# A change to a kernel

A Trainium2 kernel in Tile. Each change is traced through the code before it is run; then its result is given, and at the end why.

## The inputs

From the reference program:

~~~python
D_MODEL = 1024
BATCH = 1
SEQ = 512
DEPTH = 1
N_RET_HEADS = 8
RET_HEAD_DIM = D_MODEL // N_RET_HEADS
RET_WIDTH = N_RET_HEADS * RET_HEAD_DIM
RET_CHUNK = 128
ROPE_BASE = 10000.0
CONV_WIDTH = D_MODEL
CONV_GROUPS = 8
CONV_K = 3
FFN_HIDDEN = -(-8 * D_MODEL // (3 * 256)) * 256
EPS = 1e-6
N_MOD = 6
IN_SPLITS = [RET_WIDTH, RET_WIDTH, RET_WIDTH, RET_WIDTH,
             CONV_WIDTH, CONV_WIDTH, CONV_WIDTH,
             D_MODEL, D_MODEL]
IN_COLS = sum(IN_SPLITS)
N_DIFF_HEADS = 4
DIFF_HEAD_DIM = 64
DIFF_V_DIM = 2 * DIFF_HEAD_DIM
DIFF_WIDTH = N_DIFF_HEADS * DIFF_V_DIM
N_MLSTM_HEADS = 4
MLSTM_QK_DIM = 64
MLSTM_V_DIM = 128
MLSTM_WIDTH = N_MLSTM_HEADS * MLSTM_V_DIM
MIX_WIDTH = DIFF_WIDTH + MLSTM_WIDTH
CONV_WIDTH_2 = 4
CHUNK = 64
Q_BLOCK = 128
D_FF = 4 * D_MODEL
ROPE_THETA = 10000.0
IN_WIDTH = sum(IN_SIZES)
IN_OFFSETS = tuple(int(o) for o in np.cumsum(IN_SIZES)[:-1])
CONV_CH = 2 * N_MLSTM_HEADS * MLSTM_QK_DIM
_drawn_inputs = setup_inputs
def setup_inputs(seed=0):
    out = dict(first_inputs(seed))
    for name, value in second_inputs(seed + 1).items():
        if name != "x":
            out[name + "_2"] = value
    return out
def setup_inputs(seed=0):
    import zlib
    import numpy as np
    out = dict(_drawn_inputs(seed))
    spreads = {}
    factors = {'norm_mix_g': 8.0,
     'norm_ffn_g': 64.0,
     'conv_b_2': 8.0,
     'b_igate_2': 64.0,
     'lambda_k2_2': 6.128,
     'ret_w_out': 3.312}
    for name, (base, spread) in spreads.items():
        noise = np.random.default_rng([zlib.crc32(name.encode()), seed]).standard_normal(out[name].shape)
        drawn = base * np.exp(spread * noise) if base else spread * noise
        out[name] = __import__('jax').numpy.asarray(drawn.astype(out[name].dtype))
    for name, factor in factors.items():
        out[name] = (out[name] * factor).astype(out[name].dtype)
    return out
~~~

## The kernel

This version passes the check below. Parts that the changes do not touch are left out, as marked.

~~~python
import math
from contextlib import ExitStack
import concourse.bass as bass
import concourse.tile as tile
from concourse import mybir
from concourse._compat import with_exitstack
F32 = mybir.dt.float32
F32R = mybir.dt.float32r
I32 = mybir.dt.int32
AF = mybir.ActivationFunctionType
ALU = mybir.AluOpType
AX = mybir.AxisListType
P = 128
S = 512
D = 1024
KT = 8
NCH = 4
EPS = 1e-6
FF1 = 2816
KF1 = FF1 // P
FF2 = 4096
KF2 = FF2 // P
F_SPLIT = 16
W0 = 7
U_SPLIT = 10
DL = dict(
    rp=9.0, ro=6.0, rz=7.0, n1=2.2, n2=1.6, f1=2.5, f2=3.0, f3=2.0, g1=5.0, g2=1.5, g3=15.0, mb=5.0, mp=7.0, mz=9.0,
    d1=4.0, d2=2.0, d3=5.0, d4=5.0, d5=6.0, h1=4.0, h2=2.0, lanes=2, pool=0,
)
BUFS = dict(a=50, b=16, r=4)
TAGS = {n: "b" for n in (
    "dm rp0 rp1 rp2 rq0 rq1 rq2 roc rz ry md0 md1 md2 mp0 mp1 mp2 msq mnz mnt de dsq dp0 dp1 dp2 doc dnz scA scB "
    "s2q s3q s4q saq sbq r3s").split()}
TAGS.update({n: "r" for n in "qa qs ka ks dqa dqs dka dks cc u t0 modt mu mt fs ut xsq".split()})
PBUFS = dict(ps=4, pb=4)
PTAGS = {n: "pb" for n in (
    "cs xt rs0 rs1 rs2 rot ro rzt s2s s3s s4s sas sbs rfb rab r2b r3b r4b gb gg ge gm mb ms0 ms1 ms2 mo0 mo1 mzt "
    "ds dt dot do dzt yb ya").split()}
LAM_INIT = 0.8 - 0.6 * math.exp(-0.3 * 0)
AW = 520
V_NMG, V_NFG, V_FNG, V_PRE, V_POST, V_MLP = 0, 8, 16, 24, 32, 40
V_CW = 48
V_ADB = 72
V_CW2 = 120
V_CB2 = 136
V_DN = 140
V_MN = 141
V_N = 145
R_LAM, R_BI, R_BF = 0, 256, 260
R_N = 264
M_SHM, M_SCM, M_GTM, M_SHF, M_SCF, M_GTF = 0, 8, 16, 24, 32, 40
ADA_ORDER = [s for k in range(KT) for s in (M_SHM + k, M_SCM + k)] + [M_GTM + k for k in range(KT)]
ADA_ORDER += [s for k in range(KT) for s in (M_SHF + k, M_SCF + k)] + [M_GTF + k for k in range(KT)]
def _units():
    u = [("w0", k, W0 * P) for k in range(KT)]
    n = 0
    def main(count):
        nonlocal n
        u.extend(("ws", n + i, 1024) for i in range(count))
        n += count
    main(18 + 4 * 8 - 1 + 8 * 4 + 8)
    main(2 * KF1 + KF1)
    main(4)
    u.extend(("wm", i, 1040) for i in range(4))
    main(8 + 4 + 4 + 8 + 32 + 32)
    return u, n
@with_exitstack
def two_blocks_kernel(ctx: ExitStack, tc: tile.TileContext, args: dict, out: bass.AP, taps=None):
    nc = tc.nc
    taps = taps or {}
    const = ctx.enter_context(tc.tile_pool(name="const", bufs=1))
    pr = ctx.enter_context(tc.tile_pool(name="raw", bufs=6))
    pw = ctx.enter_context(tc.tile_pool(name="w", bufs=4))
    pa = ctx.enter_context(tc.tile_pool(name="a", bufs=1))
    pt = ctx.enter_context(tc.tile_pool(name="t", bufs=2))
    pp = ctx.enter_context(tc.tile_pool(name="ps", bufs=4, space=bass.MemoryType.PSUM))
    def A(name, dt=F32, w=S, tag=None):
        tag = tag or TAGS.get(name, "a")
        return pa.tile([P, AW], dt, tag=tag, name=name, bufs=BUFS[tag])[:, 0:w]
    def AR(name, w=S, tag=None):
        tag = tag or TAGS.get(name, "a")
        return A(name + "h", F32R, w, tag), A(name + "l", F32R, w, tag)
    def PS(name, tag=None):
        tag = tag or PTAGS.get(name, "ps")
        return pp.tile([P, S], F32, tag=tag, name=name, bufs=PBUFS[tag])
    def tap(name, ap):
        if name in taps:
            nc.sync.dma_start(out=taps[name], in_=ap)
    clock = [0.0]
    tasks = []
    def cost(n, passes=1):
        clock[0] += passes * max(n / 2.4 + 2.5, 107.0) / 1000.0
    def spawn(gen, delay=0.0):
        tasks.append([clock[0] + delay, gen])
        return tasks[-1]
    def advance(t):
        try:
            t[0] = clock[0] + next(t[1])
        except StopIteration:
            tasks.remove(t)
    def tick():
        for t in tasks:
            if t[0] <= clock[0]:
                advance(t)
                return
    waiting = []
    def queue(gen):
        def run():
            yield from gen
            lanes[0] -= 1
            start()
        waiting.append(run())
        start()
    lanes = [0]
    def start():
        while waiting and lanes[0] < DL["lanes"]:
            lanes[0] += 1
            spawn(waiting.pop(0))
    def finish(*which):
        while True:
            left = [t for t in tasks if not which or t in which]
            if not left:
                return
            t = min(left, key=lambda t: t[0])
            clock[0] = max(clock[0], t[0])
            advance(t)
    def mm3(o, a, b, first, last):
        cost(b[0].free_size(), 3)
        nc.tensor.matmul(o, a[0], b[0], start=first, stop=False)
        nc.tensor.matmul(o, a[0], b[1], start=False, stop=False)
        nc.tensor.matmul(o, a[1], b[0], start=False, stop=last)
    def split_hi(dst, src, scale=None, bias=None):
        kw = {}
        if scale is not None:
            kw["scale"] = scale
        if bias is not None:
            kw["bias"] = bias
        nc.scalar.activation(out=dst[0], in_=src, func=AF.Identity if kw else AF.Copy, **kw)
    def split_lo(dst, src, scale=None, bias=None, eng=None):
        if scale is None and bias is None:
            (eng or nc.vector).tensor_tensor(out=dst[1], in0=src, in1=dst[0], op=ALU.subtract)
        else:
            assert scale is None or bias is None
            nc.vector.scalar_tensor_tensor(
                out=dst[1], in0=src, scalar=bias if scale is None else scale, in1=dst[0],
                op0=ALU.add if scale is None else ALU.mult, op1=ALU.subtract,
            )
    def split(dst, src, scale=None, bias=None):
        split_hi(dst, src, scale, bias)
        split_lo(dst, src, scale, bias)
    units, _ = _units()
    raws, parts = {}, {}
    state = {"raw": 0, "hi": 0, "lo": 0, "next": 0, "ahead": 0, "pool": 0}
    SPLIT_AHEAD = 3
    def emit_raw(upto):
        while state["raw"] < min(upto, len(units)):
            i = state["raw"]
            name, idx, w = units[i]
            raws[i] = pr.tile([P, 1040], F32, tag="raw", name="raw")[:, 0:w]
            nc.sync.dma_start(out=raws[i], in_=args[name][idx])
            state["raw"] += 1
    def emit_hi(upto):
        while state["hi"] < min(upto, len(units)):
            i = state["hi"]
            emit_raw(i + 1)
            w = units[i][2]
            hi = pw.tile([P, 1040], F32R, tag="wh", name="wh")[:, 0:w]
            lo = pw.tile([P, 1040], F32R, tag="wl", name="wl")[:, 0:w]
            parts[i] = (hi, lo)
            split_hi(parts[i], raws[i])
            state["hi"] += 1
    def emit_lo(upto):
        while state["lo"] < min(upto, len(units)):
            i = state["lo"]
            emit_hi(i + 1)
            pool = state["pool"] and i % state["pool"] == 0
            split_lo(parts[i], raws.pop(i), eng=nc.gpsimd if pool else nc.vector)
            state["lo"] += 1
    def wnext(a, b, held=0):
        n = state["next"]
        state["next"] += 1
        ahead = state["ahead"]
        emit_hi(n + 1 + max(ahead - held, 0))
        emit_lo(n + max(ahead - max(held, 1) + 1, 1))
        hi, lo = parts.pop(n)
        return hi.rearrange("p (a b) -> p a b", a=a), lo.rearrange("p (a b) -> p a b", a=a)
    def proj_fm(o, act):
        h, l = wnext(KT, P)
        for k in range(KT):
            mm3(o, (h[:, k, :], l[:, k, :]), act[k], k == 0, k == KT - 1)
            tick()
    crow = pr.tile([P, 1040], F32, tag="raw", name="crow")[0:1, 0:D]
    nc.sync.dma_start(out=crow, in_=args["c"])
    vec = const.tile([P, V_N], F32, name="vec")
    nc.sync.dma_start(out=vec, in_=args["vec"])
    ident = const.tile([P, P], F32, name="ident")
    nc.sync.dma_start(out=ident, in_=args["ident"])
    ones = const.tile([P, P], F32, name="ones")
    nc.gpsimd.memset(ones, 1.0)
    mhalf = const.tile([P, 16], F32, name="mhalf")
    nc.gpsimd.memset(mhalf, -0.5)
    halfpi = const.tile([P, 1], F32, name="halfpi")
    nc.gpsimd.memset(halfpi, math.pi / 2)
    mod = const.tile([P, 48], F32, name="mod")
    gm = const.tile([P, 48], F32, name="gm")
    def small(name, w, dt=F32):
        return pt.tile([P, 8], dt, tag=name, name=name)[:, 0:w]
    def rstd(name, ssum, w, n=D):
        v = small(name + "v", w)
        nc.vector.tensor_scalar(out=v, in0=ssum, scalar1=1.0 / n, scalar2=EPS, op0=ALU.mult, op1=ALU.add)
        r = small(name + "r", w)
        nc.gpsimd.tensor_tensor(out=r, in0=v, in1=mhalf[:, 0:w], op=ALU.pow)
        return r
    ALL = slice(0, S)
    HALF = (slice(0, 256), slice(256, 512))
    class SumSq:
        def __init__(self, name, eng):
            self.name, self.eng, self.acc, self.last = name, eng, None, None
        def add(self, m, src, sl=ALL, scale=None):
            kw = {} if scale is None else {"scale": scale}
            q = {0: self.acc, KT - 1: self.last}.get(m)
            if q is None:
                q = A(self.name + "q")
                if m == 0:
                    self.acc = q
                elif m == KT - 1:
                    self.last = q
            nc.scalar.activation(out=q[:, sl], in_=src, func=AF.Square, **kw)
            if 0 < m < KT - 1:
                self.eng.tensor_tensor(out=self.acc[:, sl], in0=self.acc[:, sl], in1=q[:, sl], op=ALU.add)
        def done(self, chunks=range(NCH)):
            ps = PS(self.name + "s")
            for i, j in enumerate(chunks):
                c = slice(j * P, (j + 1) * P)
                nc.tensor.matmul(ps[:, i : i + 1], self.acc[:, c], ones[:, 0:1], start=True, stop=False)
                nc.tensor.matmul(ps[:, i : i + 1], self.last[:, c], ones[:, 0:1], start=False, stop=True)
                cost(1, 4)
            return ps[:, 0 : len(chunks)]
    def bcast_ps(name, r, n=NCH):
        ps = PS(name + "b")
        for j in range(n):
            nc.tensor.matmul(ps[:, j * P : (j + 1) * P], r[:, j : j + 1].to_broadcast([P, P]), ident, start=True, stop=True)
            cost(P, 2)
        return ps[:, 0 : n * P]
    def bcast(name, r):
        b = A(name + "b")
        nc.scalar.activation(out=b, in_=bcast_ps(name, r), func=AF.Copy)
        return b
    nc.scalar.activation(out=crow, in_=crow, func=AF.Silu)
    onesr = const.tile([1, P], F32R, name="onesr")
    nc.scalar.activation(out=onesr, in_=ones[0:1, :], func=AF.Copy)
    crs = [(A("ch", F32R)[0:1], A("cl", F32R)[0:1]) for _ in range(2)]
    cs = pr.tile([P, 1040], F32, tag="raw", name="cs")[:, 0:D]
    for j in range(2):
        split(crs[j], crow[:, j * S : (j + 1) * S])
        ps = PS("cs")
        for i in range(2):
            nc.tensor.matmul(ps, onesr, crs[j][i], start=i == 0, stop=i == 1)
        nc.scalar.activation(out=cs[:, j * S : (j + 1) * S], in_=ps, func=AF.Copy)
    ada_state = {"n": 0}
    def ada(count):
        for _ in range(count):
# ... lines 263 to 266 left out
            t = pr.tile([P, 1040], F32, tag="raw", name="adaw")[:, 0:D]
# ... lines 268 to 284 left out
    def part(t, sl):
        return tuple(x[:, sl] for x in t)
    ada(2)
    xtm = [[A("xtm"), A("xtm")] for j in range(NCH)]
# ... lines 289 to 291 left out
    def lagged(n, first, second, lag=2):
        for i in range(n + lag):
            if i < n:
                first(i)
            if i >= lag:
                second(i - lag)
    xsq = A("xsq")
    xr_ = [None] * NCH
    def chunk_rstd(j):
        s2 = small("xs2", 2)
        for g in range(2):
            nc.scalar.activation(out=xsq, in_=xtm[j][g], func=AF.Square, accum_out=s2[:, g : g + 1])
        s1 = small("xs1", 1)
        nc.vector.tensor_tensor(out=s1, in0=s2[:, 0:1], in1=s2[:, 1:2], op=ALU.add)
        xr_[j] = rstd("r1", s1, 1)
    def chunk_scale(j):
        for g in range(2):
            nc.vector.tensor_scalar(out=xtm[j][g], in0=xtm[j][g], scalar1=xr_[j], scalar2=None, op0=ALU.mult)
    def x_transposed(k):
        xt = PS("xt")
        for j in range(NCH):
            nc.tensor.transpose(xt[:, j * P : (j + 1) * P], xtm[j][k // 4][:, (k % 4) * P : (k % 4 + 1) * P], ident)
        return xt
    acc0 = [PS("acc", "ps" if i < 4 else "pb") for i in range(W0)]
    h = [AR("h") for k in range(KT)]
    with tc.manual_schedule(engines={mybir.EngineType.DVE, mybir.EngineType.Activation, mybir.EngineType.Pool}):
        lagged(NCH, chunk_rstd, chunk_scale, 1)
        xt = x_transposed(0)
        for k in range(KT):
# ... lines 321 to 329 left out
            for i in range(W0):
                mm3(acc0[i], (wh[:, i, :], wl[:, i, :]), h[k], k == 0, k == KT - 1)
                if i == 3 and k + 1 < KT:
                    xt = x_transposed(k + 1)
            if k + 1 < KT:
                ada(2)
    del xtm
    state["ahead"] = SPLIT_AHEAD
    freq = const.tile([P, 1], F32, name="freq")
    nc.sync.dma_start(out=freq, in_=args["freq"])
    posi = A("posi", I32)
    nc.sync.dma_start(out=posi, in_=args["pos"].broadcast_to([P, S]))
    rowv = const.tile([P, R_N], F32, name="rowv")
    nc.sync.dma_start(out=rowv, in_=args["rowv"].broadcast_to([P, R_N]))
    cv = []
    def conv_out(m, c_ps, u_ps, b_ps):
# ... lines 346 to 355 left out
        nc.vector.tensor_tensor(out=t0, in0=b_ps, in1=t0, op=ALU.mult)
        cv.append(t0)
    for m in range(2):
        conv_out(m, *acc0[3 * m : 3 * m + 3])
    sg0 = A("sg0")
    nc.scalar.activation(out=sg0, in_=acc0[6], func=AF.Silu)
    for m in range(2, KT):
        ps = []
        for i in range(3):
            p_ = PS("cvp")
            proj_fm(p_, h)
            ps.append(p_)
            ada(1)
        conv_out(m, *ps)
    posf = A("posf")
    nc.vector.tensor_copy(posf, posi)
# ... lines 372 to 389 left out
    def rope_pair(name, src, cos, sin, blk):
        a = A(name + "a")
        nc.vector.tensor_tensor(out=a, in0=src, in1=cos, op=ALU.mult)
        sw = A(name + "s")
        for p0 in range(0, P, 2 * blk):
            nc.scalar.activation(out=sw[p0 : p0 + blk], in_=src[p0 + blk : p0 + 2 * blk], func=AF.Copy)
            nc.scalar.activation(out=sw[p0 + blk : p0 + 2 * blk], in_=src[p0 : p0 + blk], func=AF.Copy)
        nc.vector.tensor_tensor(out=sw, in0=sw, in1=sin, op=ALU.mult)
        nc.vector.tensor_tensor(out=a, in0=a, in1=sw, op=ALU.add)
        o = AR(name)
        split(o, a)
        return o
    def proj_tm(act, e, n=256):
        w = [wnext(4, n, i) for i in range(2)]
        for j in range(NCH):
            for k in range(KT):
                wh, wl = w[k // 4]
                a = tuple(t[:, j * P : (j + 1) * P] for t in act[k])
                mm3(e[j], a, (wh[:, k % 4, :], wl[:, k % 4, :]), k == 0, k == KT - 1)
                if k % 2:
                    tick()
    yret = [None] * KT
    def scores_t(name, q, k):
        b0, b1, b2 = PS(name + "0"), PS(name + "1"), PS(name + "2")
        view = {0: b0, 1: b1[:, 0:384], 3: b1[:, 384:512], 2: b2[:, 0:256]}
        for n in (0, 1, 3, 2):
            kc = tuple(t[:, n * P : (n + 1) * P] for t in k)
            qc = tuple(t[:, n * P : S] for t in q)
            mm3(view[n], kc, qc, True, True)
        return view
    def transposed(name, z):
        zt = PS(name)
        for i in range(NCH):
            nc.tensor.transpose(zt[:, i * P : (i + 1) * P], z[:, i * P : (i + 1) * P], ident)
            cost(P)
        return zt
    def retention(hd, q, k, v, sg):
        dm = A("dm")
        nc.sync.dma_start(out=dm, in_=args["dmask"][:, hd, :])
        sc = scores_t("rs", q, k)
        t0, t1, t2 = A("rp0"), A("rp1"), A("rp2", w=256)
        tv = {0: t0, 1: t1[:, 0:384], 3: t1[:, 384:512], 2: t2}
        p0, p1, p2 = AR("rq0"), AR("rq1"), AR("rq2", w=256)
        for n, dst, src in ((0, p0, t0), (1, None, None), (3, p1, t1), (2, p2, t2)):
            nc.vector.tensor_tensor(out=tv[n], in0=sc[n], in1=dm[:, 0 : S - n * P], op=ALU.mult)
            if dst is not None:
                split(dst, src)
        pv = {0: p0, 1: tuple(t[:, 0:384] for t in p1), 3: tuple(t[:, 384:512] for t in p1), 2: p2}
        yield DL["rp"]
        ot = PS("rot")
        for n in range(NCH):
            mm3(ot[:, n * P : S], v[n], pv[n], n == 0, n == NCH - 1)
        oc = A("roc")
        nc.scalar.activation(out=oc, in_=ot, func=AF.Copy)
        yield DL["ro"]
        o = transposed("ro", oc)
        st = pt.tile([P, NCH, 6], F32, tag="st", name="st")
        mv = pt.tile([P, NCH, 2], F32, tag="mv", name="mv")
# ... lines 448 to 452 left out
        for i in range(NCH):
# ... lines 454 to 456 left out
            )
        yield DL["rz"]
        zt = transposed("rzt", z)
        y = A("ry")
# ... lines 461 to 463 left out
    def v_out(e2):
        vt = []
        for b in e2:
            t = AR("v")
            split(t, b)
            vt.append(t)
        return [
            [tuple(t[:, (n % 2) * 256 + hd * P : (n % 2) * 256 + (hd + 1) * P] for t in vt[n // 2]) for n in range(NCH)]
            for hd in range(2)
        ]
    v = None
    state["pool"] = DL["pool"]
    for hd in range(8):
        qk = []
        for nm in ("q", "k"):
            p_ = PS("qk")
            proj_fm(p_, h)
            qk.append(rope_pair(nm, p_, cos1, sin1, 64))
            ada(1)
        if hd % 2 == 0:
# ... lines 484 to 486 left out
        if hd:
            p_ = PS("gr")
            proj_fm(p_, h)
            sg = A("sg")
            nc.scalar.activation(out=sg, in_=p_, func=AF.Silu)
# ... lines 492 to 496 left out
    def merge_b(m):
        t = []
        for _ in range(2):
            p_ = PS("g")
            proj_fm(p_, h)
            s_ = A("sgm")
            nc.scalar.activation(out=s_, in_=p_, func=AF.Sigmoid)
            t.append(s_)
        yb = PS("yb")
        proj_fm(yb, cv)
        nc.vector.tensor_tensor(out=t[1], in0=yb, in1=t[1], op=ALU.mult)
        gates[m] = t
    def merge_a(m):
        ya = PS("ya")
        proj_fm(ya, yret)
        t = gates.pop(m)
        nc.vector.tensor_tensor(out=t[0], in0=ya, in1=t[0], op=ALU.mult)
        nc.vector.tensor_tensor(out=t[0], in0=t[0], in1=t[1], op=ALU.add)
        merged[m] = AR("mg", tag="b" if 2 * m + 2 <= BUFS["b"] - 2 else "a")
        split(merged[m], t[0])
    state["pool"] = 0
    for m in range(KT):
        t = AR("cv")
# ... lines 520 to 522 left out
    merge_b(1)
    finish()
    ada(48)
    for m in range(2, KT):
# ... lines 527 to 530 left out
    def halves_last(acts, lastk, n_m, evac, ssq, chain):
        w = [wnext(KT, P, i) for i in range(2)]
        for hf in range(2):
            b = PS("hl")
            for i in range(2):
                o = b[:, i * 256 : (i + 1) * 256]
                for n, k in enumerate(lastk):
                    mm3(o, (w[i][0][:, k, :], w[i][1][:, k, :]), part(acts[k], HALF[hf]), n == 0, n == KT - 1)
                    tick()
                evac(6 + i, o, HALF[hf])
            spawn(chain(hf))
    def norm_chain(name, ssq, then):
        def chain(hf):
            yield DL["n1"]
            s_ = ssq.done(range(2 * hf, 2 * hf + 2))
            r = rstd(name, s_, 2)
            yield DL["n2"]
            then(hf, bcast_ps(name, r, 2), r)
        return chain
    def first_tiles(outs, acts):
        w = [wnext(KT, P, i) for i in range(len(outs))]
        for hf in range(2):
            while tasks and len(tasks) > 1 - hf:
                finish(tasks[0])
            for k in range(KT):
                for o, (wh, wl) in zip(outs, w):
                    mm3(o[:, HALF[hf]], (wh[:, k, :], wl[:, k, :]), part(acts[k], HALF[hf]), k == 0, k == KT - 1)
                tick()
    ss = SumSq("s2", nc.gpsimd)
    x1 = []
    for m in range(KT):
        xr = A("xr")
        nc.sync.dma_start(out=xr, in_=args["xT"][:, m, :])
        x1.append(xr)
    def mix_evac(m, p_, sl):
        nc.vector.scalar_tensor_tensor(
            out=x1[m][:, sl], in0=p_, scalar=mod[:, M_GTM + m : M_GTM + m + 1], in1=x1[m][:, sl],
            op0=ALU.mult, op1=ALU.add,
        )
        ss.add(m, x1[m][:, sl], sl)
    for m in range(KT - 2):
        p_ = PS("mo")
        proj_fm(p_, merged)
        mix_evac(m, p_, ALL)
    h = [AR("h2") for _ in range(KT)]
# ... lines 576 to 578 left out
        def scaled(k):
            t[k] = A("modt", w=256)
            nc.vector.scalar_tensor_tensor(
                out=t[k], in0=x1[k][:, sl], scalar=gm[:, M_SCF + k : M_SCF + k + 1], in1=rb, op0=ALU.mult, op1=ALU.mult
            )
            split_hi(part(h[k], sl), t[k], bias=mod[:, M_SHF + k : M_SHF + k + 1])
        def low(k):
            split_lo(part(h[k], sl), t[k], bias=mod[:, M_SHF + k : M_SHF + k + 1])
            t[k] = None
# ... lines 588 to 591 left out
    def ftag(i):
        return "b" if i < BUFS["b"] - 2 else "a"
    def ffn_out(m, pg, pu):
        t = A("fs", tag="r" if m < F_SPLIT else ftag(F_SPLIT + m))
        nc.scalar.activation(out=t, in_=pg, func=AF.Silu)
        nc.vector.tensor_tensor(out=t, in0=pu, in1=t, op=ALU.mult)
        if m < F_SPLIT:
            o = AR("f", tag=ftag(2 * m))
            split(o, t)
            f.append(o)
        else:
            f.append(t)
    ps = [PS("fg"), PS("fu"), PS("fg")]
    first_tiles(ps, h)
    ffn_out(0, ps[0], ps[1])
    for m in range(1, KF1):
        pg = ps[2]
        if m > 1:
            pg = PS("fg")
            proj_fm(pg, h)
        pu = PS("fu")
        proj_fm(pu, h)
        ffn_out(m, pg, pu)
    del h
    g12 = const.tile([P, KT], F32, name="g12")
# ... lines 617 to 620 left out
    for m in range(KT):
        p_ = PS("dn")
        for k in range(KF1):
# ... lines 624 to 626 left out
            if m == 0 and k + 4 < KF1 and k + 4 >= F_SPLIT:
                t = f[k + 4]
                f[k + 4] = AR("f")
                split(f[k + 4], t)
            mm3(p_, (w[0][:, i % 8, :], w[1][:, i % 8, :]), f[k], k == 0, k == KF1 - 1)
        nc.vector.scalar_tensor_tensor(
            out=x1[m], in0=p_, scalar=mod[:, M_GTF + m : M_GTF + m + 1], in1=x1[m], op0=ALU.mult, op1=ALU.add
        )
        hh = AR("h3")
        split(hh, x1[m], scale=g12[:, m : m + 1])
        h.append(hh)
        ssa.add(m, x1[m])
        ssb.add(m, x1[m], scale=vec[:, V_FNG + m : V_FNG + m + 1])
    del f
    rtm = const.tile([P, NCH], F32, name="rtm")
    cos2, sin2 = A("cos2"), A("sin2")
    nc.sync.dma_start(out=cos2, in_=args["cos2"])
    nc.sync.dma_start(out=sin2, in_=args["sin2"])
    nrm = {}
    def factors():
        yield DL["f1"]
        sa_, sb_ = ssa.done(), ssb.done()
        ra = rstd("ra", sa_, NCH)
        rsq = small("rsq", NCH)
        nc.vector.tensor_tensor(out=rsq, in0=ra, in1=ra, op=ALU.mult)
        nc.vector.tensor_tensor(out=rsq, in0=rsq, in1=sb_, op=ALU.mult)
        rbn = rstd("rb", rsq, NCH)
        nc.vector.tensor_tensor(out=rtm, in0=ra, in1=rbn, op=ALU.mult)
        yield DL["f2"]
        nrm["rf"] = bcast("rf", rtm)
        yield 1.0
        rab = bcast_ps("ra", ra)
        for t in (cos2, sin2):
            nc.vector.tensor_tensor(out=t, in0=t, in1=nrm["rf"], op=ALU.mult)
        for m in range(KT):
            yield DL["f3"]
            nc.vector.scalar_tensor_tensor(
                out=x1[m], in0=x1[m], scalar=vec[:, V_FNG + m : V_FNG + m + 1], in1=rab, op0=ALU.mult, op1=ALU.mult
            )
    fac = spawn(factors())
    mqk = []
    def mqk_evac(m, p_):
        u = A("mu", w=S + 3)
        nc.gpsimd.memset(u[:, 0:3], 0.0)
        nc.vector.tensor_tensor(out=u[:, 3 : S + 3], in0=p_, in1=nrm["rf"], op=ALU.mult)
        wv = [vec[:, V_CW2 + 4 * t + m : V_CW2 + 4 * t + m + 1] for t in range(4)]
        t0 = A("mt")
        nc.vector.tensor_scalar(
            out=t0, in0=u[:, 0:S], scalar1=wv[0], scalar2=vec[:, V_CB2 + m : V_CB2 + m + 1], op0=ALU.mult, op1=ALU.add
        )
        for t in range(1, 4):
            nc.vector.scalar_tensor_tensor(out=t0, in0=u[:, t : S + t], scalar=wv[t], in1=t0, op0=ALU.mult, op1=ALU.add)
        nc.scalar.activation(out=t0, in_=t0, func=AF.Silu)
        o = AR("mqk")
        split(o, t0)
        mqk.append(o)
    ps = []
    state["pool"] = DL["pool"]
    for m in range(4):
        p_ = PS("mqk")
        proj_fm(p_, h)
        ps.append(p_)
        if m:
            if "rf" not in nrm:
                finish(fac)
            for i in range(len(mqk), m + 1):
                mqk_evac(i, ps[i])
    mvt = [(A("mvh", F32R, AW), A("mvl", F32R)) for _ in range(NCH)]
    gate = const.tile([P, 2, NCH, 4], F32, name="gate")
    for g in range(2):
        vb = [PS("mv", "pb" if g else "ps") for _ in range(NCH)]
        proj_tm(h, [b[:, 0:260] for b in vb], n=260)
        for j in range(NCH):
            r = rtm[:, j : j + 1]
            hi = mvt[j][0].rearrange("p (h e) -> p h e", h=4)[:, 2 * g : 2 * g + 2, :]
            lo = mvt[j][1].rearrange("p (h e) -> p h e", h=4)[:, 2 * g : 2 * g + 2, :]
            nc.vector.scalar_tensor_tensor(
                out=gate[:, g, j, :], in0=vb[j][:, 256:260], scalar=r, in1=rowv[:, R_BI + 4 * g : R_BI + 4 * g + 4],
                op0=ALU.mult, op1=ALU.add,
            )
            split((hi[:, :, 0:P], lo), vb[j][:, 0:256].rearrange("p (h e) -> p h e", h=2), scale=r)
            nc.scalar.activation(
                out=hi[:, :, P : P + 2], in_=ones[:, 0:4].rearrange("p (h e) -> p h e", h=2), func=AF.Copy
            )
    def g16(name):
        return const.tile([P, 16], F32, name=name)
    gi = gate[:, 0].rearrange("p a b -> p (a b)")
    gf = gate[:, 1].rearrange("p a b -> p (a b)")
    gb = const.tile([P, 32], F32, name="gb")
    gem = g16("gem")
    gbias = const.tile([P, NCH, NCH, 4], F32, name="gbias")
    mneg = A("mneg")[0:4]
    def gate_chain():
        ga, gz, gs, gq, gl = (g16(n) for n in ("ga", "gz", "gs", "gq", "gl"))
        nc.vector.scalar_tensor_tensor(out=ga, in0=gf, scalar=-1.0, in1=gf, op0=ALU.mult, op1=ALU.max)
        nc.scalar.activation(out=gz, in_=ga, func=AF.Exp, scale=-1.0)
        nc.vector.tensor_scalar(out=gq, in0=gz, scalar1=2.0, scalar2=None, op0=ALU.add)
        nc.vector.reciprocal(out=gq, in_=gq)
        nc.vector.tensor_tensor(out=gs, in0=gz, in1=gq, op=ALU.mult)
        nc.vector.tensor_tensor(out=gq, in0=gs, in1=gs, op=ALU.mult)
        nc.vector.tensor_scalar(out=gl, in0=gq, scalar1=2.0 / 17, scalar2=2.0 / 15, op0=ALU.mult, op1=ALU.add)
        for n in (13, 11, 9, 7, 5, 3, 1):
            nc.vector.tensor_tensor(out=gl, in0=gl, in1=gq, op=ALU.mult)
            nc.vector.tensor_scalar(out=gl, in0=gl, scalar1=2.0 / n, scalar2=None, op0=ALU.add)
        nc.vector.tensor_tensor(out=gl, in0=gl, in1=gs, op=ALU.mult)
        nc.vector.tensor_scalar(out=ga, in0=gf, scalar1=0.0, scalar2=None, op0=ALU.min)
        nc.vector.tensor_tensor(out=gl, in0=ga, in1=gl, op=ALU.subtract)
        tri = const.tile([P, P], F32, name="tri")
        nc.gpsimd.affine_select(
            out=tri, in_=ones, pattern=[[1, P]], compare_op=ALU.is_ge, fill=0.0, base=0, channel_multiplier=-1
        )
        yield DL["g1"]
        bps = PS("gb")
        nc.tensor.matmul(bps[:, 0:16], tri, gl, start=True, stop=True)
        nc.tensor.matmul(bps[:, 16:32], ones, gl, start=True, stop=True)
        gps = PS("gg")
        for J in range(NCH):
            nc.tensor.matmul(gps[0:4, J : J + 1], gl[:, 4 * J : 4 * J + 4], ones[:, 0:1], start=True, stop=True)
        cost(P, 8)
        nc.vector.tensor_copy(gb, bps[:, 0:32])
        ge = g16("ge")
        nc.vector.tensor_tensor(out=ge, in0=gi, in1=gb[:, 0:16], op=ALU.subtract)
        gg = const.tile([4, NCH], F32, name="gg")
        nc.vector.tensor_copy(gg, gps[0:4, 0:NCH])
        yield DL["g2"]
        eps_ = PS("ge")
        for J in range(NCH):
            nc.tensor.transpose(eps_[0:4, J * P : (J + 1) * P], ge[:, 4 * J : 4 * J + 4], ident)
            cost(P)
        sA, sB = A("scA")[0:4], A("scB")[0:4]
        nc.vector.tensor_copy(sA, eps_[0:4, :])
        step = 1
        while step < P:
            a3 = sA.rearrange("p (j c) -> p j c", j=NCH)
            b3 = sB.rearrange("p (j c) -> p j c", j=NCH)
            nc.vector.tensor_copy(b3[:, :, 0:step], a3[:, :, 0:step])
            nc.vector.tensor_tensor(out=b3[:, :, step:P], in0=a3[:, :, step:P], in1=a3[:, :, 0 : P - step], op=ALU.max)
            sA, sB = sB, sA
            step *= 2
        carry = const.tile([4, NCH], F32, name="carry")
        nc.vector.memset(carry, 0.0)
        for J in range(NCH):
            c = slice(J * P, (J + 1) * P)
            nc.vector.tensor_scalar(out=sB[:, c], in0=sA[:, c], scalar1=carry[:, J : J + 1], scalar2=None, op0=ALU.max)
            if J + 1 < NCH:
                nc.vector.tensor_tensor(
                    out=carry[:, J + 1 : J + 2], in0=sB[:, (J + 1) * P - 1 : (J + 1) * P], in1=gg[:, J : J + 1], op=ALU.add
                )
        nc.vector.tensor_scalar(out=mneg, in0=sB, scalar1=-1.0, scalar2=None, op0=ALU.mult)
        split(mn, mneg)
        for K in range(NCH):
            nc.vector.tensor_copy(gbias[:, K, K, :], ge[:, 4 * K : 4 * K + 4])
            for J in range(K + 1, NCH):
                nc.vector.tensor_tensor(
                    out=gbias[:, K, J, :], in0=gbias[:, K, J - 1, :], in1=gb[:, 16 + 4 * (J - 1) : 16 + 4 * J], op=ALU.add
                )
        yield DL["g3"]
        mps = PS("gm")
        for J in range(NCH):
            nc.tensor.transpose(mps[:, 4 * J : 4 * J + 4], mneg[:, J * P : (J + 1) * P], ident[0:4, 0:4])
            cost(P)
        nc.vector.tensor_tensor(out=gem, in0=mps[:, 0:16], in1=gb[:, 0:16], op=ALU.subtract)
        nc.scalar.activation(out=gem, in_=gem, func=AF.Exp)
    mn = (A("mnh", F32R)[0:4], A("mnl", F32R)[0:4])
    sel = A("sel", F32R)[0:4]
    nc.scalar.activation(
        out=sel.rearrange("p (a b) -> p a b", a=4), in_=ident[0:4, 0:4].unsqueeze(2).to_broadcast([4, 4, P]), func=AF.Copy
    )
    gated = spawn(gate_chain())
    omix = [None] * KT
    def head_norm(name, o, ssq, inv=None):
        if inv is not None:
            t = small(name + "t", NCH)
            nc.vector.tensor_tensor(out=t, in0=inv, in1=inv, op=ALU.mult)
            nc.vector.tensor_tensor(out=t, in0=t, in1=ssq, op=ALU.mult)
            ssq = t
        r = rstd(name, ssq, NCH, n=P)
        if inv is not None:
            nc.vector.tensor_tensor(out=r, in0=r, in1=inv, op=ALU.mult)
        z = A(name + "z")
        for i in range(NCH):
            nc.vector.tensor_scalar(
                out=z[:, i * P : (i + 1) * P], in0=o[i], scalar1=r[:, i : i + 1], scalar2=None, op0=ALU.mult
            )
        return z
    mz = [None] * 4
    def mlstm(hd):
        q = tuple(t[(hd % 2) * 64 : (hd % 2) * 64 + 64] for t in mqk[hd // 2])
        k = tuple(t[(hd % 2) * 64 : (hd % 2) * 64 + 64] for t in mqk[2 + hd // 2])
        while gated in tasks:
            yield 0.5
        mb = PS("mb")
        for i in range(2):
            nc.tensor.matmul(mb, sel[:, hd * P : (hd + 1) * P], mn[i], start=i == 0, stop=i == 1)
        cost(S, 2)
        d0, d1, d2 = A("md0"), A("md1"), A("md2", w=256)
        dv = {0: d0, 1: d1[:, 0:384], 3: d1[:, 384:512], 2: d2}
        for K in (0, 1, 3, 2):
            for J in range(K, NCH):
                nc.scalar.activation(
                    out=dv[K][:, (J - K) * P : (J - K + 1) * P], in_=mb[:, J * P : (J + 1) * P], func=AF.Exp,
                    bias=gbias[:, K, J, hd : hd + 1],
                )
            nc.gpsimd.affine_select(
                out=dv[K][:, 0:P], in_=dv[K][:, 0:P], pattern=[[1, P]], compare_op=ALU.is_ge, fill=0.0, base=0,
                channel_multiplier=-1,
            )
        yield DL["mb"]
        sc = scores_t("ms", q, k)
        p0, p1, p2 = AR("mp0"), AR("mp1"), AR("mp2", w=256)
        for K, dst, src in ((0, p0, d0), (1, None, None), (3, p1, d1), (2, p2, d2)):
            nc.vector.scalar_tensor_tensor(
                out=dv[K], in0=sc[K], scalar=64.0**-0.5, in1=dv[K], op0=ALU.mult, op1=ALU.mult
            )
            if dst is not None:
                split(dst, src)
        pv = {0: p0, 1: tuple(t[:, 0:384] for t in p1), 3: tuple(t[:, 384:512] for t in p1), 2: p2}
        yield DL["mp"]
        ob = [PS("mo0"), PS("mo1")]
        o = [ob[i // 2][:, (i % 2) * 256 : (i % 2) * 256 + 130] for i in range(NCH)]
        den = small("mden", NCH)
        ssq = small("mssq", NCH)
        for i in range(NCH):
            for n in range(i + 1):
                a = tuple(t[:, (i - n) * P : (i - n + 1) * P] for t in pv[n])
                vh = mvt[n][0][:, hd * 130 : hd * 130 + 130]
                vl = mvt[n][1][:, hd * P : (hd + 1) * P]
                nc.tensor.matmul(o[i], a[0], vh, start=n == 0, stop=False)
                nc.tensor.matmul(o[i][:, 0:P], a[0], vl, start=False, stop=False)
                nc.tensor.matmul(o[i], a[1], vh, start=False, stop=n == i)
                cost(P, 3)
        sq = A("msq")
        dcp = small("mdc", NCH)
        for i in range(NCH):
            nc.scalar.activation(
                out=sq[:, i * P : (i + 1) * P], in_=o[i][:, 0:P], func=AF.Square, accum_out=ssq[:, i : i + 1]
            )
            nc.vector.tensor_copy(dcp[:, i : i + 1], o[i][:, P : P + 1])
        nc.vector.scalar_tensor_tensor(out=den, in0=dcp, scalar=-1.0, in1=dcp, op0=ALU.mult, op1=ALU.max)
        nc.vector.tensor_tensor(
            out=den, in0=den, in1=gem.rearrange("p (j h) -> p j h", h=4)[:, :, hd], op=ALU.max
        )
        inv = small("minv", NCH)
        nc.vector.reciprocal(out=inv, in_=den)
        z = head_norm("mn", [t[:, 0:P] for t in o], ssq, inv)
        yield DL["mz"]
        mz[hd] = A("mz")
        nc.scalar.activation(
            out=mz[hd], in_=transposed("mzt", z), func=AF.Identity, scale=vec[:, V_MN + hd : V_MN + hd + 1]
        )
    lam = const.tile([P, 4], F32, name="lam")
    lscr = const.tile([P, 64], F32, name="lscr")
    for i in range(2):
        nc.vector.tensor_tensor_reduce(
            out=lscr, in0=rowv[:, R_LAM + 128 * i : R_LAM + 128 * i + 64],
            in1=rowv[:, R_LAM + 128 * i + 64 : R_LAM + 128 * i + 128], scale=1.0, scalar=0.0,
            op0=ALU.mult, op1=ALU.add, accum_out=lam[:, i : i + 1],
        )
    tc.keep_in_program_order(nc.scalar.activation(out=lam[:, 0:2], in_=lam[:, 0:2], func=AF.Exp))
    nc.vector.tensor_tensor(out=lam[:, 2:3], in0=lam[:, 1:2], in1=lam[:, 0:1], op=ALU.subtract)
    nc.vector.tensor_scalar(out=lam[:, 2:3], in0=lam[:, 2:3], scalar1=LAM_INIT, scalar2=None, op0=ALU.subtract)
    nlam = lam[:, 2:3]
    dng = const.tile([P, 1], F32, name="dng")
    nc.vector.tensor_scalar(out=dng, in0=vec[:, V_DN : V_DN + 1], scalar1=1.0 - LAM_INIT, scalar2=None, op0=ALU.mult)
    cmask = const.tile([P, P], F32, name="cmask")
    nc.gpsimd.memset(cmask, 0.0)
    nc.gpsimd.affine_select(
        out=cmask, in_=cmask, pattern=[[-1, P]], compare_op=ALU.is_ge, fill=-1e30, base=0, channel_multiplier=1
    )
    def diff(hd, q, k, v):
        ssq = small("dssq", NCH)
        sq = A("dsq")
        es = {}
        def probs(i):
            n = (i + 1) * P
            e = []
            mx = small("dmx", 2)
            nb = small("dnb", 2)
            l = small("dl", 2)
            for cpt in range(2):
                rows = slice(cpt * 64, cpt * 64 + 64)
                sc = PS("ds")
                mm3(
                    sc[:, 0:n], tuple(t[rows, i * P : n] for t in q), tuple(t[rows, 0:n] for t in k), True, True
                )
                nc.vector.tensor_tensor(out=sc[:, i * P : n], in0=sc[:, i * P : n], in1=cmask, op=ALU.add)
                nc.vector.reduce_max(out=mx[:, cpt : cpt + 1], in_=sc[:, 0:n], axis=AX.X)
                nc.vector.tensor_scalar(
                    out=nb[:, cpt : cpt + 1], in0=mx[:, cpt : cpt + 1], scalar1=-0.125, scalar2=None, op0=ALU.mult
                )
                t = A("de", w=n)
                nc.scalar.activation(
                    out=t, in_=sc[:, 0:n], func=AF.Exp, scale=0.125, bias=nb[:, cpt : cpt + 1],
                    accum_out=l[:, cpt : cpt + 1],
                )
                e.append(t)
            nc.vector.reciprocal(out=l, in_=l)
            nc.vector.tensor_tensor(out=l[:, 1:2], in0=l[:, 1:2], in1=nlam, op=ALU.mult)
            nc.vector.tensor_scalar(out=e[0], in0=e[0], scalar1=l[:, 0:1], scalar2=None, op0=ALU.mult)
            nc.vector.scalar_tensor_tensor(
                out=e[0], in0=e[1], scalar=l[:, 1:2], in1=e[0], op0=ALU.mult, op1=ALU.add
            )
            es[i] = e[0]
        p0, p1, p2 = AR("dp0"), AR("dp1"), AR("dp2", w=256)
        pv = {0: p0, 1: tuple(t[:, 0:384] for t in p1), 3: tuple(t[:, 384:512] for t in p1), 2: p2}
        probs(0)
        for i in range(NCH):
            yield DL["d1"]
            if i + 1 < NCH:
                probs(i + 1)
            yield DL["d2"]
            tp = PS("dt")
            for j in range(i + 1):
                nc.tensor.transpose(tp[:, j * P : (j + 1) * P], es[i][:, j * P : (j + 1) * P], ident)
                cost(P)
            for j in range(i + 1):
                split(part(pv[j], slice((i - j) * P, (i - j + 1) * P)), tp[:, j * P : (j + 1) * P])
        yield DL["d3"]
        ot = PS("dot")
        for n in range(NCH):
            mm3(ot[:, n * P : S], v[n], pv[n], n == 0, n == NCH - 1)
        oc = A("doc")
        nc.scalar.activation(out=oc, in_=ot, func=AF.Copy)
        yield DL["d4"]
        o = transposed("do", oc)
        for i in range(NCH):
            nc.scalar.activation(
                out=sq[:, i * P : (i + 1) * P], in_=o[:, i * P : (i + 1) * P], func=AF.Square,
                accum_out=ssq[:, i : i + 1],
            )
        z = head_norm("dn", [o[:, i * P : (i + 1) * P] for i in range(NCH)], ssq)
        yield DL["d5"]
        omix[hd] = AR("om")
        split(omix[hd], transposed("dzt", z), scale=dng)
    dv = []
    def dqk_proj():
        res = []
        for nm in ("dq", "dk"):
            p_ = PS(nm)
            proj_fm(p_, h)
            res.append(rope_pair(nm, p_, cos2, sin2, 32))
        return res
    def dv_proj():
# ... lines 970 to 972 left out
        for b in range(2):
            t = AR("dvt")
            for c in range(2):
                cs_ = slice(c * 256, (c + 1) * 256)
                split(tuple(x[:, cs_] for x in t), vb[b][:, cs_], scale=rtm[:, 2 * b + c : 2 * b + c + 1])
            vt.append(t)
        for hd in range(2):
            dv.append(
                [tuple(t[:, (n % 2) * 256 + hd * P : (n % 2) * 256 + (hd + 1) * P] for t in vt[n // 2]) for n in range(NCH)]
            )
    for hd in range(4):
# ... lines 984 to 994 left out
    for hd in range(4):
        p_ = PS("mo")
        proj_fm(p_, h)
        t = A("mos")
        nc.vector.tensor_tensor(out=t, in0=p_, in1=nrm["rf"], op=ALU.mult)
        nc.scalar.activation(out=t, in_=t, func=AF.Sigmoid)
        mo.append(t)
    del h
    finish()
    for hd in range(4):
        nc.vector.tensor_tensor(out=mo[hd], in0=mo[hd], in1=mz[hd], op=ALU.mult)
        omix[4 + hd] = AR("om")
        split(omix[4 + hd], mo[hd])
    state["pool"] = 0
    ss = SumSq("s3", nc.gpsimd)
    ss4 = SumSq("s4", nc.gpsimd)
    mixed = [A("mix") for m in range(KT)]
    def wo_evac(m, p_, sl):
        nc.scalar.activation(out=mixed[m][:, sl], in_=p_, func=AF.Identity, scale=vec[:, V_POST + m : V_POST + m + 1])
        ss.add(m, p_, sl)
    for m in range(KT - 2):
        p_ = PS("wo")
        proj_fm(p_, omix)
        wo_evac(m, p_, ALL)
    x2 = mixed
# ... lines 1020 to 1025 left out
        def first(m):
            nc.gpsimd.tensor_tensor(out=mixed[m][:, sl], in0=mixed[m][:, sl], in1=rs, op=ALU.mult)
            nc.vector.tensor_tensor(out=mixed[m][:, sl], in0=mixed[m][:, sl], in1=x1[m][:, sl], op=ALU.add)
            split_hi(part(h[m], sl), x2[m][:, sl], scale=vec[:, V_MLP + m : V_MLP + m + 1])
# ... lines 1030 to 1037 left out
    def r4_chain():
        yield DL["h1"]
        s_ = ss4.done()
        r = rstd("r4", s_, NCH)
        yield DL["h2"]
        nc.scalar.activation(out=r4b, in_=bcast_ps("r4", r), func=AF.Copy)
    x2t = [[None, None] for _ in range(NCH)]
    def x2_transpose(j, g):
        tp = PS("xt")
        for i in range(4):
            nc.tensor.transpose(tp[:, i * P : (i + 1) * P], x2[4 * g + i][:, j * P : (j + 1) * P], ident)
            cost(P)
        t = A("x2t")
        nc.scalar.activation(out=t, in_=tp, func=AF.Copy)
        x2t[j][g] = t
    u = []
    def up_evac(m, p_):
        t = A("ut", tag="r" if m < U_SPLIT else "a")
        nc.vector.tensor_tensor(out=t, in0=p_, in1=r4b, op=ALU.mult)
        nc.vector.scalar_tensor_tensor(out=t, in0=t, scalar=0.0, in1=t, op0=ALU.max, op1=ALU.mult)
        if m < U_SPLIT:
            o = AR("u", tag=ftag(2 * m))
            split(o, t)
            u.append(o)
        else:
            u.append(t)
    first = [PS("up") for _ in range(3)]
    first_tiles(first, h)
    r4t = spawn(r4_chain())
    p_ = PS("up")
    proj_fm(p_, h)
    first.append(p_)
    finish(r4t)
    for m in range(4):
        up_evac(m, first[m])
    for m in range(4, KF2):
        p_ = PS("up")
        proj_fm(p_, h)
        up_evac(m, p_)
        if m < 12:
# ... lines 1078 to 1082 left out
    for j in range(2):
        nc.sync.dma_start(out=g5[j], in_=args["g5"][:, j * S : (j + 1) * S].broadcast_to([P, S]))
    acc = [[PS("d2", "ps" if j < 2 else "pb") for _ in range(2)] for j in range(NCH)]
    def down(j, k, uk, w):
        for g in range(2):
            mm3(
                acc[j][g], tuple(t[:, j * P : (j + 1) * P] for t in uk),
                tuple(t[:, g * S : (g + 1) * S] for t in w), k == 0, k == KF2 - 1,
            )
    TAIL = 3
    tail = []
    for k in range(KF2):
# ... lines 1095 to 1101 left out
        wh, wl = wnext(1, D, max(k - (KF2 - TAIL), 0))
# ... lines 1103 to 1106 left out
        else:
            tail.append((k, uk, w))
    for j in range(NCH):
        for k, uk, w in tail:
# ... lines 1111 to 1125 left out
def _f32(v):
    import numpy as np
    return np.float32(v)
_OUT = ((S, D), "float32")
def _arrays(inputs):
    import numpy as np
    g = {n: np.asarray(a) for n, a in inputs.items()}
    def col(a, n):
        return a.reshape(n, P).T
    def fm(w, m):
        kt = w.shape[0] // P
        return w.reshape(kt, P, -1)[:, :, m * P : (m + 1) * P].transpose(1, 0, 2).reshape(P, kt * P)
    def tm(w, c0):
        t = w[:, c0 : c0 + 256].reshape(KT, P, 256)
        return [t[4 * i : 4 * i + 4].transpose(1, 0, 2).reshape(P, 1024) for i in range(2)]
# ... lines 1141 to 1149 left out
    tiles = [t for m in range(2) for t in (c0 + m, u0 + m, b0 + m)] + [g0]
# ... lines 1151 to 1172 left out
    def dqk(m):
        return [fm(w_in2, m), fm(w_in2, 4 + m)]
# ... lines 1175 to 1208 left out
    out["cos2"] = np.tile(np.cos(ang), (4, 1)).astype(f32)
    out["sin2"] = np.tile(np.concatenate([-np.sin(ang), np.sin(ang)]), (2, 1)).astype(f32)
    out["ident"] = np.eye(P, dtype=f32)
    return {n: np.ascontiguousarray(a) for n, a in out.items()}
def kernel(**inputs):
# ... lines 1214 to 1218 left out
    args = {
        n: nc.dram_tensor(f"in_{n}", a.shape, mybir.dt.from_np(a.dtype), kind="ExternalInput").ap()
        for n, a in arrays.items()
    }
    out = nc.dram_tensor("out_0_dram", _OUT[0], mybir.dt.from_np(np.dtype(_OUT[1])), kind="ExternalOutput").ap()
# ... lines 1224 to 1228 left out
~~~

## The check

Each version is built for the chip and then run in the instruction-level simulator with its race detector on. The run must end, and the outputs must be finite and agree with the reference within bounds. A version can fail by a data race, a semaphore race, a deadlock, NaN or inf, wrong values, a read of memory that it has not written, or a refusal by the build. The simulator fills memory that was never written with NaN and refuses most reads of bytes that still belong to an earlier tile. Tile gives a tile its slot at its first write; tiles of one tag take their slots in the order in which the code first writes them, while other ready work may be reordered; a deadlock over slots is found when the kernel is built.

## Change 1, to the kernel above

~~~diff
--- before.py
+++ after.py
@@ -27,7 +27,7 @@
     rp=9.0, ro=6.0, rz=7.0, n1=2.2, n2=1.6, f1=2.5, f2=3.0, f3=2.0, g1=5.0, g2=1.5, g3=15.0, mb=5.0, mp=7.0, mz=9.0,
     d1=4.0, d2=2.0, d3=5.0, d4=5.0, d5=6.0, h1=4.0, h2=2.0, lanes=2, pool=0,
 )
-BUFS = dict(a=50, b=16, r=4)
+BUFS = dict(a=50, b=14, r=6)
 TAGS = {n: "b" for n in (
     "dm rp0 rp1 rp2 rq0 rq1 rq2 roc rz ry md0 md1 md2 mp0 mp1 mp2 msq mnz mnt de dsq dp0 dp1 dp2 doc dnz scA scB "
     "s2q s3q s4q saq sbq r3s").split()}
~~~

### Trace

1. Hunk, `BUFS = dict(a=50, b=14, r=6)`. Tag `b` loses two slots, `r` gains two, and `a` stays at 50. `BUFS["b"]` is also read by `merge_a` and `ftag`, so tiles named `mg`, `f` and `u` may change tag. PSUM counts stay 4 and 4.

2. Space: 50+16+4 = 70 and 50+14+6 = 70 slots of 520 four-byte words. The total is unchanged, so there is no space fault.

3. Do two lanes still fit in 14 `b` slots?
   - Retention leaves six `rq` tiles across a yield. A second lane peaks at rq0, rq1 (4) + rp2 (1) + rq2 (2) = 7, so 13.
   - mLSTM peaks at md2 + six `mp` = 7 and rests at 6.
   - Diff rests at six `dp` plus es[3] = 7. Its peak after `probs(3)` is dp0, dp1 (4) + es[2] + two `de` = 7.
   - The worst pair is 14. `scA` and `scB` belong to the gate chain, before mLSTM takes any `b` tile.

   It closes on the count.

4. `tag="b" if 2 * m + 2 <= BUFS["b"] - 2 else "a"`: the limit falls from 14 to 12, so merged[6] moves to `a`. m=0 and m=5 stay in `b`; m=7 was already in `a`. The merge loop's ordering lines are left out. On the printed lines, `mg` waits on no later consumer of itself, and `h` and `cv` are released as the merges end. No fault is shown here.

5. `ftag(i)` now gives `b` only for i < 12. In the first FFN, `AR("f", tag=ftag(2 * m))` puts m=0..5 in `b` and m=6..15 in `a` (20 tiles). m=16..21 adds six `fs` tiles in `a`. With x1 (8) and h2 (16) the total is 50, exactly full. Even a delayed fs(21) could wait for h2, whose last reads are the m=21 projections.

6. In the `dn` loop, `a` holds x1 8 + f 20 + 12 = 40. h3 for m=0..4 fills 50, and h3[5] waits for an f tile read last at m=7. Can the m=7 matmuls run? They need weights (own pools) and PSUM freed by the x1 update, which takes no `a` slot. `saq`/`sbq` squares also wait for `b` slots in either version (14+2 of 16, now 12+2 of 14). Other ready work may pass them, so this closes.

7. The up projection uses `o = AR("u", tag=ftag(2 * m))` for m < `U_SPLIT` = 10. Formerly m=7, 8, 9 were in `a` (6 tiles); now m=6..9 are (8 tiles). `A("ut", tag="r" if m < U_SPLIT else "a")` adds 22 more for m=10..31, each held until the down projection. The larger `r` does not take these.

8. What else holds `a` then? The `h` pairs account for 16, all read until `proj_fm(p_, h)` at m=31. `x2t` accounts for 8, from `A("x2t")`, and its transposes fall under `if m < 12`. `r4b` is an SBUF tile read by each `up_evac`. Its allocation is left out, but `TAGS` has no `r4b`, so `A("r4b")` would default to `a`. The base is 25. The old `mixed` tiles are free after the transposes.

9. Before the change, 25 slots remain: 6 for `u` and 19 for `ut` m=10..28. Evacuations 29, 30 and 31 wait, holding three `up` PSUM tiles. `PS("up")` has default tag `ps` with four slots, so projection 31 still runs and frees `h`.

10. After the change, 25 slots remain: 8 for `u` and 17 for `ut` m=10..26. Evacuation 27 waits for an `a` slot. `up` tiles 27, 28, 29 and 30 occupy all four `ps` slots, and their reader `in0=p_, in1=r4b` cannot write `t`. Projection 31 needs a fifth `ps` slot, so `h` keeps its last read pending and releases nothing.

11. Can another release break it? `u` is read by `down`, whose accumulators for j=0 and j=1 take `ps` slots only after the `up` tiles; `ut` (m=10..31) is read last by the splits into `us` in the down loop, and `us` takes `a` slots only after all `ut`; `x2t` is for the end. If `r4b` were outside `a`, `ut` would reach m=27 and 28..31 would just fill four banks, so the conclusion rests on that default tag. Reordering does not help, since every remaining `ut` write needs an `a` slot.

12. Forecast: lane use of `b` fits at 14, and the first FFN fits at 50. The first fault is the slot cycle in the second MLP: `ut`(27) waits for `h`, `h` for projection 31, projection 31 for PSUM, and PSUM for `ut`(27). The build should find it as a deadlock. The hidden tag of `r4b` is the remaining doubt.

Verdict before the run: it deadlocks (chance of passing: 24 in 100).

### Result

The version deadlocked.

~~~text
DeadlockException: Deadlock detected!
Tile ut_11606 (needed by I-11607, InstTensorTensor from kernel.py::1056) is waiting for a slot of tag 'a' of pool 'a' (bufs=50); all of that tag's slots are held by h4h_10196, h4h_10198, h4h_10200, h4h_10202, h4h_10204, h4h_10206, h4h_10208, h4h_10210, h4l_10197, h4l_10199, h4l_10201, h4l_10203, h4l_10205, h4l_10207, h4l_10209, h4l_10211, r4b_10212, uh_10837, uh_10882, uh_10927, uh_10972, ul_10838, ul_10883, ul_10928, ul_10973, ut_11014, ut_11055, ut_11096, ut_11130, ut_11164, ut_11198, ut_11232, ut_11266, ut_11300, ut_11334, ut_11368, ut_11402, ut_11436, ut_11470, ut_11504, ut_11538, ut_11572 [cut]
Tile up_11711 (needed by I-11718, InstMatmult from kernel.py::129) is waiting for a slot of tag 'ps' of pool 'ps' (bufs=4); all of that tag's slots are held by up_11575, up_11609, up_11643, up_11677.
Tile wh_11759 (needed by I-11761, InstActivation from kernel.py::138) is waiting for a slot of tag 'wh' (without tag= or offset=, a tile's tag is its name) of pool 'w' (bufs=4); all of that tag's slots are held by wh_11612, wh_11646, wh_11680, wh_11714.
Tile raw_11937 (needed by I-11938, InstDMACopy from kernel.py::160) is waiting for a slot of tag 'raw' (without tag= or offset=, a tile's tag is its name) of pool 'raw' (bufs=6); all of that tag's slots are held by raw_11757, raw_11787, raw_11817, raw_11847, raw_11877, raw_11907.
If the tiles on a line above must be live at the same time, raise bufs= for their tag or give some of them another tag.
  line 1224, in kernel: with tile.TileContext(nc) as tc:
~~~

## Why change 1 failed

Another version passed the same check. Against the failing version (the hunks that bear on the fault; 4 others are left out):

~~~diff
--- before.py
+++ after.py
@@ -27,7 +27,7 @@
     rp=9.0, ro=6.0, rz=7.0, n1=2.2, n2=1.6, f1=2.5, f2=3.0, f3=2.0, g1=5.0, g2=1.5, g3=15.0, mb=5.0, mp=7.0, mz=9.0,
     d1=4.0, d2=2.0, d3=5.0, d4=5.0, d5=6.0, h1=4.0, h2=2.0, lanes=2, pool=0,
 )
-BUFS = dict(a=50, b=14, r=6)
+BUFS = dict(a=50, b=16, r=4)
 TAGS = {n: "b" for n in (
     "dm rp0 rp1 rp2 rq0 rq1 rq2 roc rz ry md0 md1 md2 mp0 mp1 mp2 msq mnz mnt de dsq dp0 dp1 dp2 doc dnz scA scB "
     "s2q s3q s4q saq sbq r3s").split()}
~~~

The message shows a slot cycle in the second MLP. With `b=14`, `ftag` gives `b` only while `i < BUFS["b"] - 2`, that is i < 12. So `AR("u", tag=ftag(2 * m))` puts m=6..9 in `a` (eight tiles) instead of m=7..9 (six).

The message prints 42 holders of `a`: sixteen `h4`, `r4b`, eight `u` halves and seventeen `ut` (m=10..26). Eight more are cut off, likely `x2t`, making 50. `ut_11606` (m=27) therefore waits. The `ps` slots are held by `up_11575`, `up_11609`, `up_11643` and `up_11677`, by count m=27..30, whose `up_evac` needs an `a` slot for `t`. `up_11711` (m=31) gets no slot, and `h4` must stay until that projection has read it. The `wh` and `raw` lines are the weight prefetch stalled behind it.

The first hunk, back to `b=16, r=4`, moves u[6] to `b`. Then `ut` reaches m=28, the `up` tiles of m=29 and m=30 wait, projection 31 takes a third slot and `h4` is released. This is a cure by count, with one `ps` slot to spare. The deciding rule, a tile waits until a slot of its tag is free, comes from the message; the counts come from the code.

On a chip. The build stops while the instructions are being ordered, so no program exists and nothing reaches a chip.

The trace in hindsight. Steps 7 to 10 decided it: eight `u` tiles, seventeen `ut`, `ut` 27 waiting, `up` 27 to 30 filling `ps`, all matched by the message.

Step 8 relied on left-out lines for `r4b`, for the eight `x2t` tiles and for the release of the old `mixed` tiles. The message prints `r4b` in `a` and so settles the doubt in steps 11 and 12. The `x2t` eight fit the cut part of the list, but are not printed. Step 3 partly relied on left-out `retention` lines, and step 4 on the left-out merge loop. The build got past the places in steps 3 to 6 and first stopped in the up projection; their values were not run.

To carry over. When a tag's slot count changes, find every expression that reads that count to choose a tag. Then recount the tag that receives the moved tiles, at the point where waiting evacuations could fill the PSUM slots that the last reader of a held tile needs.
